# A change to a kernel

A Trainium2 kernel in Tile for eight cores. Each change is traced through the code before it is run; then its result is given, and at the end why.

## The inputs

From the reference program:

~~~python
D_MODEL = 2048
BATCH = 1
SEQ = 256
DEPTH = 1
HEAD_DIM = 64
N_NSA_HEADS = D_MODEL // (2 * HEAD_DIM)
N_NSA_KV = N_NSA_HEADS // 4
NSA_HPG = N_NSA_HEADS // N_NSA_KV
N_SB_HEADS = D_MODEL // (4 * HEAD_DIM)
N_FOX_HEADS = D_MODEL // (4 * HEAD_DIM)
MIX_WIDTH = (N_NSA_HEADS + N_SB_HEADS + N_FOX_HEADS) * HEAD_DIM
CMP_LEN = 32
CMP_STRIDE = 16
SLC_LEN = 64
SLC_TOPK = 8
WINDOW = 512
Q_BLOCK = 128
N_GROUPS = 4
EXPERTS_PER_GROUP = 4
N_EXPERTS = N_GROUPS * EXPERTS_PER_GROUP
INNER_TOPK = 2
D_FF_EXPERT = D_MODEL // 8
ALPHA = (2 * DEPTH) ** 0.25
BETA_INIT = (8 * DEPTH) ** -0.25
EPS = 1e-5
NEG_BIG = -1e30
SEL_BONUS = 1e6
NSA_Q_W = N_NSA_HEADS * HEAD_DIM
NSA_KV_W = N_NSA_KV * HEAD_DIM
SB_W = N_SB_HEADS * HEAD_DIM
FOX_W = N_FOX_HEADS * HEAD_DIM
PROJ_SIZES = (NSA_Q_W, NSA_KV_W, NSA_KV_W, NSA_KV_W, NSA_KV_W, NSA_KV_W, NSA_KV_W, 3 * N_NSA_HEADS, SB_W, SB_W, SB_W, FOX_W, FOX_W, FOX_W, N_FOX_HEADS)
V_PARTS = (2, 4, 6, 10, 13)
F32 = jnp.float32
~~~

The reference program's inputs, by name, type and shape, before any split over the cores:

~~~text
x: bfloat16 [1, 256, 2048]
w_in: bfloat16 [1, 2048, 5688]
cmp_pos_k: bfloat16 [1, 32, 64]
cmp_w1_k: bfloat16 [1, 32, 64, 64]
cmp_w2_k: bfloat16 [1, 64, 64]
cmp_pos_v: bfloat16 [1, 32, 64]
cmp_w1_v: bfloat16 [1, 32, 64, 64]
cmp_w2_v: bfloat16 [1, 64, 64]
fox_forget_bias: bfloat16 [1, 8]
norm_nsa: bfloat16 [1, 1024]
norm_sb: bfloat16 [1, 512]
norm_fox: bfloat16 [1, 512]
w_out: bfloat16 [1, 2048, 2048]
ln1_g: bfloat16 [1, 2048]
ln1_b: bfloat16 [1, 2048]
router_group_w: bfloat16 [1, 2048, 4]
router_group_b: bfloat16 [1, 4]
router_expert_w: bfloat16 [1, 2048, 16]
router_expert_b: bfloat16 [1, 16]
expert_w_gate: bfloat16 [1, 16, 2048, 256]
expert_w_up: bfloat16 [1, 16, 2048, 256]
expert_w_down: bfloat16 [1, 16, 256, 2048]
ln2_g: bfloat16 [1, 2048]
ln2_b: bfloat16 [1, 2048]
~~~

## The kernel

This version passes the check below. Parts that the changes do not touch are left out, as marked.

~~~python
import contextlib
import numpy as np
import ml_dtypes
from concourse import mybir, bass
BF = mybir.dt.bfloat16
F32 = mybir.dt.float32
ACT = mybir.ActivationFunctionType
ALU = mybir.AluOpType
AX = mybir.AxisListType
GROUP = [list(range(8))]
ALPHA = 2.0 ** 0.25
EPS = 1e-5
NEG = -1e30
CORES = ("core_a", "core_b", "hbm")
C_NQ, C_CK, C_CV, C_SK, C_SV, C_WK, C_WV, C_NG = 0, 1024, 1280, 1536, 1792, 2048, 2304, 2560
C_SBQ, C_SBK, C_SBV, C_FQ, C_FK, C_FV, C_FF = 2608, 3120, 3632, 4144, 4656, 5168, 5680
def input_shard_spec():
    return {
        "w_out": (None, None, CORES),
        "fox_forget_bias": (None, CORES),
        "norm_sb": (None, CORES),
        "norm_fox": (None, CORES),
        "expert_w_gate": (None, CORES, None, None),
        "expert_w_up": (None, CORES, None, None),
        "expert_w_down": (None, None, None, CORES),
    }
def _consts():
    p = np.arange(128)
    ident = np.eye(128)
# ... lines 30 to 42 left out
    iota1 = np.tile(np.arange(1, 129)[None, :], (128, 1))
    cb = np.concatenate([ident, causal, strict_t, u, nl, cmask.reshape(128, 32), iota1, valid], axis=1)
# ... lines 45 to 60 left out
def kernel(tc, ins, outs):
# ... lines 62 to 64 left out
    e3_d = nc.inline_tensor(e3_np, name="e3")
    cb_d = nc.inline_tensor(cb_np, name="cb")
    sl_d = nc.inline_tensor(sl_np, name="slopes")
    own_d = nc.inline_tensor(own_np, name="ownm")
    V, S, T, G = nc.vector, nc.scalar, nc.tensor, nc.gpsimd
    D = nc.sync
# ... lines 71 to 76 left out
    with contextlib.ExitStack() as st:
        pool = st.enter_context(tc.sbuf_pool(name="sb", bufs=1))
        pp = st.enter_context(tc.psum_pool(name="ps", bufs=2))
        st.enter_context(tc.manual_schedule(engines={mybir.EngineType.PE, mybir.EngineType.DVE, mybir.EngineType.Activation, mybir.EngineType.Pool}))
        def sb(shape, dt, name, tag=None):
            return pool.tile(shape, dt, name=name, tag=tag or name)
        def ps(shape, dt, tag):
            return pp.tile(shape, dt, name=tag, tag=tag)
        xs = sb([128, 2, 2048], BF, "xs", "big0")
        cb = sb([128, cb_np.shape[1]], BF, "cb")
        x_v = x_d.rearrange("(t p) c -> p t c", p=128)
        D.dma_start(out=xs[:, :, 0:1024], in_=x_v[:, :, 0:1024])
        D.dma_start(out=cb[:], in_=cb_d[:, :])
        D.dma_start(out=xs[:, :, 1024:2048], in_=x_v[:, :, 1024:2048])
        ident = cb[:, 0:128]
        causal = cb[:, 128:256]
        strict_t = cb[:, 256:384]
        cmask = cb[:, 640:672]
        iota1 = cb[:, 672:800]
        ub = cb[:, 384:512]
        cf = sb([128, 384], F32, "cf")
        ones2 = sb([128, 256], F32, "ones2")
        onesb = sb([128, 128], BF, "onesb")
        zb = sb([128, 512], BF, "zb")
        V.memset(zb[:], 0.0)
        def warm(n, N=256):
            wt = ps([128, 512], F32, "pp")
            for _ in range(n):
                T.matmul(wt[:, 0:N], zb[:, 0:128], zb[:, 0:N], start=True, stop=True)
        warm(18)
        validf = sb([128, 2], F32, "validf")
        epst = sb([128, 1], F32, "epst")
        hTv = sb([64, 4, 32], BF, "hTv")
        G.memset(hTv[:], 0.0)
        vc = sb([128, 4, 64], BF, "vc")
        G.memset(vc[:], 0.0)
        pc = sb([128, 2, 4, 32], BF, "pc")
        G.memset(pc[:], 0.0)
        G.memset(ones2[:, 0:128], 1.0)
        G.memset(ones2[:, 128:256], -1.0)
        G.memset(onesb[:], 1.0 / 1024)
        G.memset(epst[:], EPS)
        G.tensor_copy(cf[:, 0:128], ident)
        G.tensor_copy(cf[:, 128:384], cb[:, 384:640])
        G.tensor_copy(validf[:], cb[:, 800:802])
        identf, f_u, f_nl = cf[:, 0:128], cf[:, 128:256], cf[:, 256:384]
        f_one, f_none = ones2[:, 0:128], ones2[:, 128:256]
        def wdma(t_ap, cols, off):
            D.dma_start(out=t_ap, in_=w_in[:, :, bass.ds(off, cols)])
        w_q = sb([128, 16, 256], BF, "w_q", "wq")
        wdma(w_q[:], 256, C_NQ + grp * 256)
        w_k = sb([128, 16, 64], BF, "w_k")
        wdma(w_k[:], 64, C_SK + par * 512 + grp * 64)
        qT = sb([67, 4, 256], BF, "qT")
        kT = sb([67, 256], BF, "kT")
        kcT = sb([67, 16], BF, "kcT")
        qF = sb([67, 256], BF, "qF")
        kF = sb([67, 256], BF, "kF")
        e3 = sb([67, 3], F32, "e3")
        G.memset(qF[64:67, :], 1.0)
        D.dma_start(out=qT[64:67].rearrange("p h t -> p (h t)"), in_=sl_d[bass.ds(pid, 1), :, :].rearrange("a r c -> (a r) c"))
        D.dma_start(out=kT[64:67, :], in_=aug_d[:, 0:256])
        D.dma_start(out=kcT[64:67, :], in_=aug_d[:, 256:272])
        D.dma_start(out=e3[64:67, :], in_=e3_d[:, :])
# ... lines 141 to 145 left out
        D.dma_start(out=fb[:], in_=ins["fox_forget_bias"][0].partition_broadcast(128))
        own = sb([128, 34], F32, "own")
        D.dma_start(out=own[:], in_=own_d[bass.ds(pid, 1), :].rearrange("a c -> (a c)").partition_broadcast(128))
        def wload2(off0, off1, name, tag):
            t = sb([128, 16, 128], BF, name, tag)
            wdma(t[:, :, 0:64], 64, off0)
            wdma(t[:, :, 64:128], 64, off1)
            return t
# ... lines 154 to 159 left out
        for i, s in enumerate("kv"):
            for half in range(2):
                D.dma_start(out=cw1[half * 64:half * 64 + 64, i, :, :],
                            in_=ins["cmp_w1_" + s][0, half * 16:half * 16 + 16].rearrange("l d e -> d l e"))
            D.dma_start(out=cw2[:, i, :], in_=ins["cmp_w2_" + s][0])
        w_sb = wload2(C_SBQ + pid * 64, C_SBK + pid * 64, "w_sb", "wt1")
# ... lines 166 to 170 left out
        D.dma_start(out=ngc[0:64, :], in_=ins["norm_sb"][0].rearrange("(p o) -> p o", o=1))
        D.dma_start(out=ngc[64:128, :], in_=ins["norm_fox"][0].rearrange("(p o) -> p o", o=1))
        ngr = sb([8, 128], BF, "ngr")
        D.dma_start(out=ngr[:], in_=ins["norm_nsa"][0].rearrange("(k p) -> k p", p=128))
        w_o = sb([128, 2, 8, 256], BF, "w_o")
        wo_d = ins["w_out"][0]
        D.dma_start(out=w_o[:, 0], in_=wo_d[0:1024].rearrange("(r p) c -> p r c", p=128))
        D.dma_start(out=w_o[0:64, 1], in_=wo_d[1024:1536].rearrange("(r p) c -> p r c", p=64))
        xo = sb([128, 2, 256], BF, "xo")
        D.dma_start(out=xo[:], in_=x_v[:, :, bass.ds(pid * 256, 256)])
        D.dma_start(out=w_o[64:128, 1], in_=wo_d[1536:2048].rearrange("(r p) c -> p r c", p=64))
        def gate_dma(t_ap, src_ap):
            G.tensor_copy(t_ap, src_ap)
        xT = sb([128, 16, 256], BF, "xT", "big1")
        for kq in range(4):
            pt = ps([128, 4, 256], BF, "pt")
            for j in range(4):
                k = kq * 4 + j
                for tt in range(2):
                    T.transpose(pt[:, j, tt * 128:(tt + 1) * 128], xs[:, tt, k * 128:(k + 1) * 128], ident)
            if kq % 2 == 0:
                V.tensor_copy(xT[:, kq * 4:kq * 4 + 4, :], pt[:])
            else:
                S.copy(xT[:, kq * 4:kq * 4 + 4, :], pt[:])
        def projT(w, M=128, c0=0):
            acc = ps([128, 256], F32, "pp")
            for k in range(16):
                T.matmul(acc[0:M, :], w[:, k, c0:c0 + M], xT[:, k, :], start=(k == 0), stop=(k == 15))
            return acc
        def qk_pair(w, qd, kd):
            a = projT(w)
            V.tensor_scalar(qd, a[0:64, :], 0.125, None, op0=ALU.mult)
            S.copy(kd, a[64:128, :])
        def projN(w, c0, N):
            acc = ps([128, 2, 256], F32, "pp")
            for tt in range(2):
                for k in range(16):
                    T.matmul(acc[:, tt, 0:N], xT[:, k, tt * 128:(tt + 1) * 128], w[:, k, c0:c0 + N], start=(k == 0), stop=(k == 15))
            return acc
        for i in range(2):
            a = projT(w_q, 128, i * 128)
            V.tensor_scalar(qT[0:64, 2 * i], a[0:64], 0.125, None, op0=ALU.mult)
            S.mul(qT[0:64, 2 * i + 1], a[64:128], 0.125)
        a = projT(w_k, 64)
        S.copy(kT[0:64], a[0:64])
        nm = sb([128, 2, 4], F32, "nm")
        rs = sb([128, 2, 4], F32, "rs")
        PTs = []
        def scores(pr):
            sA = ps([128, 2, 256], F32, "sc")
            sB = ps([128, 2, 128], F32, "sc")
            for h in range(2):
                hh = 2 * pr + h
                T.matmul(sA[:, h, :], qT[:, hh, 128:256], kT[:, :], start=True, stop=False)
                T.matmul(sA[:, h, 128:256], ident, causal, start=False, stop=True)
            for h in range(2):
                hh = 2 * pr + h
                T.matmul(sB[:, h, :], qT[:, hh, 0:128], kT[:, 0:128], start=True, stop=False)
                T.matmul(sB[:, h, :], ident, causal, start=False, stop=True)
            P = sb([128, 6, 128], BF, f"P{pr}")
            V.reduce_max(nm[:, 1, 2 * pr:2 * pr + 2], sA[:], axis=AX.X, negate=True)
            V.reduce_max(nm[:, 0, 2 * pr:2 * pr + 2], sB[:], axis=AX.X, negate=True)
            for h in range(2):
                hh = 2 * pr + h
                S.activation(P[:, 2 + 2 * h:4 + 2 * h, :].rearrange("p a b -> p (a b)"), sA[:, h, :], ACT.Exp, bias=nm[:, 1, hh:hh + 1], accum_out=rs[:, 1, hh:hh + 1])
            for h in range(2):
                hh = 2 * pr + h
                S.activation(P[:, h, :], sB[:, h, :], ACT.Exp, bias=nm[:, 0, hh:hh + 1], accum_out=rs[:, 0, hh:hh + 1])
            return P
        def ptrans(pr, P):
            ptp = ps([128, 6, 128], BF, "pt")
            for i in range(6):
                T.transpose(ptp[:, i, :], P[:, i, :], ident)
            PT = sb([128, 6, 128], BF, f"PT{pr}")
            V.tensor_copy(PT[:, 0:3], ptp[:, 0:3])
            S.copy(PT[:, 3:6], ptp[:, 3:6])
            return PT
        def pv(PT):
            po = ps([128, 2, 2, 64], F32, "po")
            for h in range(2):
                T.matmul(po[:, 0, h, :], PT[:, h, :], v1[:, 0, :], start=True, stop=True)
            for h in range(2):
                T.matmul(po[:, 1, h, :], PT[:, 2 + 2 * h, :], v1[:, 0, :], start=True, stop=False)
                T.matmul(po[:, 1, h, :], PT[:, 3 + 2 * h, :], v1[:, 1, :], start=False, stop=True)
            return po
        a = projN(w_v1, 0, 77)
        P0 = scores(0)
# ... lines 258 to 262 left out
        V.tensor_copy(v1[:], a[:, :, 0:64])
        S.activation(gt[:], a[:, :, 64:76], ACT.Exp, scale=-1.0)
        V.tensor_tensor(fz[:], a[:, :, 76], fb[:].to_broadcast([128, 2]), op=ALU.add)
        S.activation(fa[:], fz[:], ACT.Abs)
        S.activation(fa[:], fa[:], ACT.Exp, scale=-1.0)
        S.activation(fa[:], fa[:], ACT.Ln, bias=1.0)
        V.tensor_scalar(gt[:], gt[:], 1.0, None, op0=ALU.add)
        V.reciprocal(gt[:], gt[:])
        V.tensor_scalar(fz[:], fz[:], -1.0, 0.0, op0=ALU.mult, op1=ALU.max)
        V.tensor_tensor(nlf[:], fz[:], fa[:], op=ALU.add)
        posT = sb([128, 32], F32, "posT")
        pst = ps([128, 32], BF, "pt")
        T.transpose(pst[:], posr[:].rearrange("l i d -> l (i d)"), ident[0:32, 0:32])
        V.tensor_copy(posT[:], pst[:])
# ... lines 277 to 279 left out
        P1 = scores(1)
# ... lines 281 to 285 left out
        cps = ps([67, 256], F32, "po")
# ... lines 287 to 300 left out
        G.tensor_scalar(c1[r3, 2], cbh[r3, 2], e3[r3, 2:3], None, op0=ALU.mult)
        G.tensor_tensor(c1[r3, 0], c1[r3, 0], c1[r3, 1], op=ALU.add)
        G.tensor_tensor(kF[r3], c1[r3, 0], c1[r3, 2], op=ALU.add)
        warm(8)
        PTs.append(ptrans(0, P0))
        hps = ps([64, 2, 16], F32, "po")
        for i in range(2):
            for l in range(16):
# ... lines 309 to 313 left out
        V.tensor_tensor(hg[:], hx[:], hx[:], op=ALU.mult)
        V.tensor_scalar(hg[:], hg[:], 0.044715, 1.0, op0=ALU.mult, op1=ALU.add)
        V.tensor_tensor(hg[:], hg[:], hx[:], op=ALU.mult)
        S.activation(hg[:], hg[:], ACT.Exp, scale=-2.0 * 0.7978845608028654)
        gtv = gt[:].rearrange("p t (h j) -> p t h j", j=3)
        gsel = sb([128, 2, 4], F32, "gsel")
        gsl2 = sb([128, 2, 4], F32, "gsl2")
        V.tensor_scalar(gsel[:], gtv[:, :, :, 1], own[:, 32:33], None, op0=ALU.mult)
        V.tensor_scalar(gsl2[:], gtv[:, :, :, 2], own[:, 33:34], None, op0=ALU.mult)
        V.tensor_tensor(gsel[:], gsel[:], gsl2[:], op=ALU.add)
        V.tensor_scalar(hg[:], hg[:], 1.0, None, op0=ALU.add)
        V.reciprocal(hg[:], hg[:])
        V.tensor_tensor(hT[:], hg[:, 0], hx[:, 0], op=ALU.mult)
        V.tensor_tensor(hTv[:, :, 0:15], hg[:, 1].unsqueeze(1).to_broadcast([64, 4, 15]), hx[:, 1].unsqueeze(1).to_broadcast([64, 4, 15]), op=ALU.mult)
        PTs.append(ptrans(1, P1))
        V.reciprocal(rs[:], rs[:])
        V.tensor_tensor(rs[:], rs[:], gsel[:], op=ALU.mult)
        qS = sb([64, 256], BF, "qS")
        kS = sb([64, 256], BF, "kS")
        qk_pair(w_sb, qS[:], kS[:])
        kps = ps([64, 16], F32, "po")
        vps = ps([128, 64], F32, "po")
        T.matmul(kps[:, 0:15], cw2[:, 0, :], hT[:], start=True, stop=True)
        T.matmul(vps[:], hTv[:].rearrange("p h n -> p (h n)"), cw2[:, 1, :], start=True, stop=True)
        V.tensor_copy(kcT[0:64, 0:15], kps[:, 0:15])
        for h in range(4):
            hp = slice(32 * h, 32 * h + 32)
            (V.tensor_copy if h % 2 else S.copy)(vc[hp, h, :], vps[hp, :])
        def zmm(t, final):
            T.matmul(t[:, 0:256], kS[:, 0:128], qS[:, :], start=True, stop=False)
            T.matmul(t[:, 0:128], ident, strict_t, start=False, stop=final)
            T.matmul(t[:, 256:384], kS[:, 128:256], qS[:, 128:256], start=True, stop=False)
            T.matmul(t[:, 256:384], ident, strict_t, start=False, stop=final)
        zA = ps([128, 384], F32, "sc")
        zmm(zA, True)
        sp = sb([128, 384], F32, "sp")
        sa = sb([128, 384], F32, "sa")
        S.activation(sa[:], zA[:], ACT.Abs)
        S.activation(sa[:], sa[:], ACT.Exp, scale=-1.0)
        S.activation(sa[:], sa[:], ACT.Ln, bias=1.0)
        on = sb([128, 2, 4, 64], F32, "on")
        for pr in range(2):
            po = pv(PTs[pr])
            hs = slice(2 * pr, 2 * pr + 2)
            V.tensor_tensor(on[:, :, hs], po[:], rs[:, :, hs].unsqueeze(3).to_broadcast([128, 2, 2, 64]), op=ALU.mult)
        sC = ps([128, 2, 4, 16], F32, "sc")
        for tt in range(2):
# ... lines 361 to 378 left out
        ptc = ps([128, 2, 128], BF, "pt")
        for tt in range(2):
            T.transpose(ptc[:, tt, :], pc[:, tt].rearrange("p h n -> p (h n)"), ident)
        V.tensor_copy(pcT[:], ptc[:])
        zB = ps([128, 384], F32, "sc")
# ... lines 384 to 386 left out
        poc = ps([128, 2, 4, 64], F32, "po")
        for tt in range(2):
# ... lines 389 to 394 left out
        oc = sb([128, 2, 4, 64], F32, "oc")
# ... lines 396 to 403 left out
        AG = "R p f -> S p R f"
        wgu = [sb([128, 16, 512], BF, f"wgu{e}") for e in range(2)]
        def egate(e, i, q, gate):
            gate_dma(wgu[e][0:1, 8 * q, 256 * i:256 * i + 1], gate)
        def eload(e, i, q):
            src = ins[("expert_w_gate", "expert_w_up")[i]][0, e].rearrange("(k p) c -> p k c", p=128)
            D.dma_start(out=wgu[e][:, 8 * q:8 * q + 8, 256 * i:256 * i + 256], in_=src[:, 8 * q:8 * q + 8])
        with tc.collective(replica_groups=GROUP, shared_outs=[ev1a[:], ev1b[:]], sems=2) as cc:
            pot = ps([128, 2, 256], BF, "pt")
# ... lines 413 to 418 left out
            pn = ps([128, 8], BF, "pt")
# ... lines 420 to 422 left out
            sF = ps([128, 384], F32, "sc")
# ... lines 424 to 429 left out
            PF = sb([128, 3, 128], BF, "PF")
# ... lines 431 to 442 left out
            pos_ = ps([128, 2, 64], F32, "po")
# ... lines 444 to 446 left out
            ptf = ps([128, 3, 128], BF, "pt")
            for i in range(3):
                T.transpose(ptf[:, i, :], PF[:, i, :], ident)
            PFT = sb([128, 3, 128], BF, "PFT")
# ... lines 451 to 457 left out
            pof = ps([128, 2, 64], F32, "po")
# ... lines 459 to 468 left out
            pob = ps([128, 256], BF, "pt")
# ... lines 470 to 484 left out
        rb = sb([128, 20], BF, "rb")
        lno = sb([128, 3, 256], BF, "lno")
        lgo = sb([2, 128], BF, "lgo")
        D.dma_start(out=rgw[:], in_=ins["router_group_w"][0].rearrange("(p k) c -> p k c", p=128))
        D.dma_start(out=rew[:], in_=ins["router_expert_w"][0].rearrange("(p k) c -> p k c", p=128))
        D.dma_start(out=gpk[:, 0, :], in_=ins["ln1_g"][0].rearrange("(p k) -> p k", p=128))
        D.dma_start(out=gpk[:, 1, :], in_=ins["ln1_b"][0].rearrange("(p k) -> p k", p=128))
        D.dma_start(out=lgo[:], in_=ins["ln1_g"][0, bass.ds(pid * 256, 256)].rearrange("(j p) -> j p", j=2))
        D.dma_start(out=ow[:, :, 0:4], in_=ins["router_group_w"][0, bass.ds(pid * 256, 256)].rearrange("(j p) c -> p j c", j=2))
        D.dma_start(out=ow[:, :, 4:20], in_=ins["router_expert_w"][0, bass.ds(pid * 256, 256)].rearrange("(j p) c -> p j c", j=2))
        D.dma_start(out=gbr[0:16, :], in_=ins["ln1_g"][0].rearrange("(k p) -> k p", p=128))
        D.dma_start(out=gbr[16:32, :], in_=ins["ln1_b"][0].rearrange("(k p) -> k p", p=128))
        D.dma_start(out=rb[:, 0:4], in_=ins["router_group_b"][0].partition_broadcast(128))
        D.dma_start(out=rb[:, 4:20], in_=ins["router_expert_b"][0].partition_broadcast(128))
        for i, nm_ in enumerate(("ln1_g", "ln1_b", "ln2_g")):
            D.dma_start(out=lno[:, i, :], in_=ins[nm_][0, bass.ds(pid * 256, 256)].partition_broadcast(128))
        gb2 = sb([2, 2048], BF, "gb2")
        D.dma_start(out=gb2[0:1, :], in_=ins["ln2_g"][0].unsqueeze(0))
        D.dma_start(out=gb2[1:2, :], in_=ins["ln2_b"][0].unsqueeze(0))
        ev1 = ev1b[:].bitcast(BF)
        for e, i, q in ((0, 0, 0), (0, 0, 1), (0, 1, 0), (0, 1, 1), (1, 0, 0)):
            eload(e, i, q)
        pgb = ps([128, 34], BF, "pt")
# ... lines 508 to 515 left out
        grw = sb([128, 2, 20, 16], F32, "grw")
        grs = sb([128, 2, 20], F32, "grs")
# ... lines 518 to 522 left out
        for i in range(2):
            G.tensor_tensor(grw[:, i], rwf[:], gpf[:, i, :].unsqueeze(1).to_broadcast([128, 20, 16]), op=ALU.mult)
        G.tensor_tensor(owf[:], ow[:], gof[:].unsqueeze(2).to_broadcast([128, 2, 20]), op=ALU.mult)
        xoT = ps([128, 2, 256], BF, "pt")
        for j in range(2):
            for tt in range(2):
                T.transpose(xoT[:, j, tt * 128:(tt + 1) * 128], xo[:, tt, j * 128:(j + 1) * 128], ident)
        xa = sb([128, 2, 256], F32, "xa")
        S.mul(xa[:], xoT[:], ALPHA)
        nsum = sb([128, 4, 512], BF, "nsum")
        nsq = sb([128, 4, 512], BF, "nsq")
        e1 = ev1a[:].rearrange("p (g b) t c -> p g b (t c)", b=2)
        nsv = nsum[:].rearrange("p g (t c) -> p (g t) c", c=256)
        nqv = nsq[:].rearrange("p g (t c) -> p (g t) c", c=256)
        for q in range(2):
            gs = slice(2 * q, 2 * q + 2)
            V.tensor_tensor(nsum[:, gs], e1[:, gs, 0], e1[:, gs, 1], op=ALU.add)
            if q == 0:
                S.activation(nsq[:, gs], nsum[:, gs], ACT.Square)
        V.tensor_tensor(nsq[:, 2:4], nsum[:, 2:4], nsum[:, 2:4], op=ALU.mult)
        warm(6)
        m0 = ps([128, 2, 256], F32, "pt")
        for j in range(2):
            for k in range(8):
                T.matmul(m0[:, j, :], w_o[:, 0, k, j * 128:(j + 1) * 128], nsv[:, k, :], start=(k == 0), stop=(k == 7))
        ssn = ps([128, 256], F32, "po")
        for k in range(8):
            T.matmul(ssn[:], onesb[:], nqv[:, k, :], start=(k == 0), stop=(k == 7))
        mine2 = [sb([128, 256], BF, f"mine2{t_}") for t_ in range(2)]
        ev2 = [sb([128, 8, 256], BF, f"ev2{t_}", ("cw1", "ev21")[t_]) for t_ in range(2)]
        mine3 = sb([128, 2, 26], F32, "mine3")
        ev3 = sb([128, 8, 52], F32, "ev3")
        ccol = sb([128, 2, 4, 2], F32, "ccol")
        crow = sb([2, 2, 512], BF, "crow")
        def wsums(e):
            pc_ = ps([128, 4, 2], F32, "po")
            for g4 in range(4):
                for k in range(16):
                    T.matmul(pc_[:, g4, :], wgu[e][:, k, g4 * 128:(g4 + 1) * 128], gbb[:, :, k], start=(k == 0), stop=(k == 15))
            V.tensor_copy(ccol[:, e], pc_[:])
        def wrows(e, groups):
            pr_ = ps([2, 512], F32, "pt")
            for g4 in groups:
                T.transpose(pr_[:, g4 * 128:(g4 + 1) * 128], ccol[:, e, g4, :], identf)
            if len(groups) == 4:
                V.tensor_copy(crow[:, e, :], pr_[:])
            else:
                cv, pv_ = (t.rearrange("p (i f c) -> p i f c", i=2, f=2)[:, :, groups[0]] for t in (crow[:, e, :], pr_[:]))
                V.tensor_copy(cv, pv_)
        def bcast(dst, col):
            T.matmul(dst, col.to_broadcast([128, 128]), identf, start=True, stop=True)
        with tc.collective(replica_groups=GROUP, shared_outs=[ev2[0][:], ev2[1][:], ev3[:]], sems=3) as cc:
            rinv = sb([128, 4], F32, "rinv")
            V.reduce_sum(rinv[:], ev1b[:, :, 128:132].rearrange("p r s -> p s r"), axis=AX.X)
            S.activation(rinv[:], rinv[:], ACT.Ln, bias=epst[:])
            S.activation(rinv[:], rinv[:], ACT.Exp, scale=-0.5)
            rinn = sb([128, 256], F32, "rinn")
            S.activation(rinn[:], ssn[:], ACT.Ln, bias=epst[:])
            S.activation(rinn[:], rinn[:], ACT.Exp, scale=-0.5)
            rbc = ps([128, 2, 2, 128], F32, "po")
            for sg_ in range(2):
                for tt in range(2):
                    bcast(rbc[:, sg_, tt, :], rinv[:, tt * 2 + sg_:tt * 2 + sg_ + 1])
            rT = sb([128, 2, 256], F32, "rT")
            V.tensor_tensor(rT[:], m0[:], rinn[:].unsqueeze(1).to_broadcast([128, 2, 256]), op=ALU.mult)
            V.tensor_tensor(rT[:], rT[:], xa[:], op=ALU.add)
            mj = []
            for j in range(2):
                m1 = ps([128, 256], F32, "sc")
                m2 = ps([128, 256], F32, "pp")
                for k in range(8):
                    T.matmul(m1[:], w_o[0:64, 1, k, j * 128:(j + 1) * 128], ev1[0:64, k, 0:256], start=(k == 0), stop=(k == 7))
                    T.matmul(m2[:], w_o[64:128, 1, k, j * 128:(j + 1) * 128], ev1[64:128, k, 0:256], start=(k == 0), stop=(k == 7))
                mj.append((m1, m2))
            rB = sb([128, 2, 256], F32, "rB", "on")
            S.copy(rB[:, 0], rbc[:, 0].rearrange("p t c -> p (t c)"))
            V.tensor_copy(rB[:, 1], rbc[:, 1].rearrange("p t c -> p (t c)"))
            tmp = sb([128, 2, 256], F32, "tmp", "oc")
            for j in range(2):
                m1, m2 = mj[j]
                V.tensor_tensor(tmp[:, 0], m1[:], rB[:, 0], op=ALU.mult)
                V.tensor_tensor(rT[:, j], rT[:, j], tmp[:, 0], op=ALU.add)
                V.tensor_tensor(tmp[:, 1], m2[:], rB[:, 1], op=ALU.mult)
                V.tensor_tensor(rT[:, j], rT[:, j], tmp[:, 1], op=ALU.add)
                S.mul(mine2[j][:], rT[:, j], gof[:, j:j + 1])
                inc = cc.remote_dma_broadcast_einops(ev2[j][:], mine2[j][:], remote_sem=cc.sems[j], repeat=AG)
                cc.wait_inc(cc.sems[j], inc, acquire=[ev2[j][:]])
            wsums(0)
            ptr = ps([128, 2, 256], F32, "pt")
            pl = ps([128, 2, 20], F32, "po")
            for j in range(2):
                for tt in range(2):
                    T.transpose(ptr[:, tt, j * 128:(j + 1) * 128], rT[:, j, tt * 128:(tt + 1) * 128], identf)
            for tt in range(2):
                for j in range(2):
                    T.matmul(pl[:, tt, :], rT[:, j, tt * 128:(tt + 1) * 128], owf[:, j, :], start=(j == 0), stop=(j == 1))
            r = sb([128, 2, 256], F32, "r")
            for tt in range(2):
                V.bn_stats(mine3[:, tt, 0:6], ptr[:, tt])
            V.tensor_copy(mine3[:, :, 6:26], pl[:])
            S.copy(r[:], ptr[:])
            inc = cc.remote_dma_broadcast_einops(ev3[:], mine3[:].rearrange("p t c -> p (t c)"), remote_sem=cc.sems[2], repeat=AG)
            cc.wait_inc(cc.sems[2], inc, acquire=[ev3[:]])
        V.reduce_sum(grs[:], grw[:], axis=AX.X)
        gb = ps([128, 40], F32, "po")
        T.matmul(gb[:], f_one, grs[:].rearrange("p i c -> p (i c)"), start=True, stop=True)
        GB = sb([128, 2, 20], F32, "GB")
        V.tensor_copy(GB[:, 0, :], gb[:, 0:20])
        V.tensor_tensor(GB[:, 1, :], gb[:, 20:40], rb[:], op=ALU.add)
        wd_d = ins["expert_w_down"][0].rearrange("e (f p) c -> p e f c", p=128)
        wd = [sb([128, 4, 2, 256], BF, f"wd{q}", f"wt{q}") for q in range(4)]
        for i, q in ((0, 1), (1, 0), (1, 1)):
            egate(1, i, q, mine3[0:1, 0, 0:1])
            eload(1, i, q)
        for q in range(4):
            gate_dma(wd[q][0:1, 0, 0, 0:1], mine3[0:1, 0, 0:1])
            D.dma_start(out=wd[q][:], in_=wd_d[:, 4 * q:4 * q + 4])
        murow = sb([2, 256], BF, "murow")
        G4 = [(0, 0), (1, 0), (0, 1), (1, 1)]
        acc = []
        for e in range(2):
            acc.append([ps([128, 2, 256], F32, "pp"), ps([128, 2, 256], F32, "sc")])
        def gu(e, f, i, j, first):
            for r_ in range(8):
                c0 = i * 256 + f * 128
                T.matmul(acc[e][f][:, i, :], wgu[e][:, 2 * r_ + j, c0:c0 + 128], ev2[j][:, r_, :], start=(first and r_ == 0 and i == 0), stop=False)
        def corr(e, f):
            for i in range(2):
                c0 = i * 256 + f * 128
                T.matmul(acc[e][f][:, i, :], crow[:, e, c0:c0 + 128], murow[:], start=False, stop=(i == 1))
        for j in range(2):
            for i, f in G4:
                gu(0, f, i, j, j == 0)
        def gu1(f, i, pcf):
            for j in range(2):
                for r_ in range(8):
                    k = 2 * r_ + j
                    w_ = wgu[1][:, k, i * 256 + f * 128:i * 256 + f * 128 + 128]
                    fst = i == 0 and j == 0 and r_ == 0
                    T.matmul(acc[1][f][:, i, :], w_, ev2[j][:, r_, :], start=fst, stop=False)
                    T.matmul(pcf[:, i, :], w_, gbb[:, :, k], start=fst, stop=(i == 1 and j == 1 and r_ == 7))
        pcf = ps([128, 2, 2], F32, "po")
        gu1(0, 0, pcf)
        gu1(0, 1, pcf)
        def ln_stats(ev, name, n):
            mv = sb([128, n, 2], F32, name + "mv")
            g = sb([128, n, 8, 6], F32, name + "g")
            V.tensor_copy(g[:], ev.rearrange("p r t c -> p t r c"))
            for tt in range(n):
                V.bn_aggr(mv[:, tt, :], g[:, tt].rearrange("p r c -> p (r c)"))
            rstd = sb([128, n], F32, name + "rstd")
            nmr = sb([128, n], F32, name + "nmr")
            lnv = sb([128, n], F32, name + "lnv")
            S.activation(lnv[:], mv[:, :, 1], ACT.Ln, bias=epst[:])
            S.activation(rstd[:], lnv[:], ACT.Exp, scale=-0.5)
            V.scalar_tensor_tensor(nmr[:], mv[:, :, 0], -1.0, rstd[:], op0=ALU.mult, op1=ALU.mult)
            return mv, lnv, rstd, nmr
        ev3v = ev3[:].rearrange("p r (t c) -> p r t c", t=2)
        mv, lnv, rstd, nmr = ln_stats(ev3v[:, :, :, 0:6], "l1", 2)
        ms = sb([128, 2, 2], F32, "ms")
        V.tensor_scalar(ms[:, :, 0], mv[:, :, 0], -1.0, None, op0=ALU.mult)
        S.activation(ms[:, :, 1], lnv[:], ACT.Exp, scale=0.5)
        lg = sb([128, 2, 20], F32, "lg")
        V.reduce_sum(lg[:], ev3v[:, :, :, 6:26].rearrange("p r t c -> p t c r"), axis=AX.X)
        for tt in range(2):
            V.scalar_tensor_tensor(lg[:, tt], lg[:, tt], rstd[:, tt:tt + 1], GB[:, 1, :], op0=ALU.mult, op1=ALU.add)
            V.scalar_tensor_tensor(lg[:, tt], GB[:, 0, :], nmr[:, tt:tt + 1], lg[:, tt], op0=ALU.mult, op1=ALU.add)
        gm = sb([128, 2], F32, "gm")
        oh = sb([128, 2, 4], F32, "oh")
        ge = sb([128, 2, 4], F32, "ge")
        gw = sb([128, 2], F32, "gw")
        V.reduce_max(gm[:], lg[:, :, 0:4], axis=AX.X)
        V.tensor_tensor(ge[:], lg[:, :, 0:4], gm[:].unsqueeze(2).to_broadcast([128, 2, 4]), op=ALU.subtract)
        V.tensor_scalar(oh[:], ge[:], 0.0, -1e30, op0=ALU.is_lt, op1=ALU.mult)
# ... lines 697 to 701 left out
        for tt in range(2):
# ... lines 703 to 720 left out
        for tt in range(2):
# ... lines 722 to 728 left out
        pms = ps([2, 256], F32, "pt")
        for tt in range(2):
# ... lines 731 to 733 left out
        for i in range(3):
            pB = ps([128, 256], F32, "pt")
            for tt in range(2):
                bcast(pB[:, tt * 128:(tt + 1) * 128], rows[:, tt, i:i + 1])
            (S.copy if i % 2 else V.tensor_copy)(B3[:, i], pB[:])
        wrows(0, range(4))
        ev4t = [sb([128, 2, 8, 256], BF, f"ev4{e}", ("wq", "big2")[e]) for e in range(2)]
        ev4 = [[ev4t[e][:, f] for f in range(2)] for e in range(2)]
        py = [ps([128, 256], F32, "po") for _ in range(2)]
        def down(e, f, tt):
            for rr in range(8):
                T.matmul(py[tt][:], ev4[e][f][:, rr, tt * 128:(tt + 1) * 128], wd[rr // 2][:, (rr % 2) * 2 + e, f, :],
                         start=(e == 0 and f == 0 and rr == 0), stop=(e == 1 and f == 1 and rr == 7))
        with tc.collective(replica_groups=GROUP, shared_outs=[ev4t[0][:], ev4t[1][:]], sems=4) as cc:
            def finish_expert(e, f):
                A = acc[e][f]
                sg = sb([128, 256], F32, f"sg{e}{f}", f"sg{f}")
                su = sb([128, 256], F32, f"su{e}{f}", f"su{f}")
                hid = sb([128, 256], BF, f"hid{e}{f}", f"hid{f}")
                V.tensor_tensor(sg[:], A[:, 0], B3[:, 0], op=ALU.mult)
                S.activation(sg[:], sg[:], ACT.Silu)
                V.tensor_tensor(su[:], A[:, 1], B3[:, 1 + e], op=ALU.mult)
                V.tensor_tensor(hid[:], su[:], sg[:], op=ALU.mult)
                s_ = cc.sems[2 * e + f]
                inc = cc.remote_dma_broadcast_einops(ev4[e][f], hid[:], remote_sem=s_, repeat=AG)
                cc.wait_inc(s_, inc, acquire=[ev4[e][f]])
            corr(0, 0)
            finish_expert(0, 0)
            corr(0, 1)
            finish_expert(0, 1)
            V.tensor_copy(ccol[:, 1, 0:3:2], pcf[:])
            wrows(1, (0, 2))
            pcf = ps([128, 2, 2], F32, "pt")
            gu1(1, 0, pcf)
            corr(1, 0)
            finish_expert(1, 0)
            gu1(1, 1, pcf)
            V.tensor_copy(ccol[:, 1, 1:4:2], pcf[:])
            down(0, 0, 0)
            wrows(1, (1, 3))
            down(0, 0, 1)
            corr(1, 1)
            finish_expert(1, 1)
            S.preload_act_table_set("natural_log_exp_and_others")
            down(0, 1, 0)
            down(0, 1, 1)
        G.tensor_copy(lnf[:], lno[:])
        ho = sb([128, 2, 256], F32, "ho")
        for tt in range(2):
            G.tensor_scalar(ho[:, tt], r[:, tt], rstd[:, tt:tt + 1], nmr[:, tt:tt + 1], op0=ALU.mult, op1=ALU.add)
            G.tensor_tensor(ho[:, tt], ho[:, tt], lnf[:, 0], op=ALU.mult)
            G.tensor_tensor(ho[:, tt], ho[:, tt], lnf[:, 1], op=ALU.add)
        r2 = sb([128, 2, 256], F32, "r2")
        mine5 = [sb([128, 134], F32, f"mine5{t_}") for t_ in range(2)]
        ev5 = [sb([128, 8, 134], F32, f"ev5{t_}") for t_ in range(2)]
        y = [sb([128, 2048], BF, f"y{t_}", ("y0", "nsum")[t_]) for t_ in range(2)]
        od = outs[0][0].rearrange("(t p) c -> p t c", p=128)
        with tc.collective(replica_groups=GROUP, shared_outs=[ev5[0][:], ev5[1][:]], sems=2) as cc:
            def send5(tt):
                V.scalar_tensor_tensor(r2[:, tt], ho[:, tt], ALPHA, py[tt][:], op0=ALU.mult, op1=ALU.add)
                V.bn_stats(mine5[tt][:, 128:134], r2[:, tt])
                V.tensor_tensor(mine5[tt][:, 0:128].bitcast(BF), r2[:, tt], lnf[:, 2], op=ALU.mult)
                inc = cc.remote_dma_broadcast_einops(ev5[tt][:], mine5[tt][:], remote_sem=cc.sems[tt], repeat=AG)
                cc.wait_inc(cc.sems[tt], inc, acquire=[ev5[tt][:]])
            for e, f, tt in ((1, 0, 0), (1, 1, 0)):
                down(e, f, tt)
            send5(0)
            down(1, 0, 1)
            down(1, 1, 1)
            send5(1)
        ms2 = sb([128, 2, 2], F32, "ms2")
        mrow2 = sb([2, 2, 128], BF, "mrow2")
        rs2 = []
        pfs = {}
        def stats2(tt):
            mv2, lnv2, rstd2, _ = ln_stats(ev5[tt][:, :, 128:134].unsqueeze(2), f"l2{tt}", 1)
            rs2.append(rstd2)
            V.tensor_scalar(ms2[:, tt, 0:1], mv2[:, :, 0], -1.0, None, op0=ALU.mult)
            S.activation(ms2[:, tt, 1:2], lnv2[:], ACT.Exp, scale=0.5)
            pm2 = ps([2, 128], F32, "po")
            T.transpose(pm2[:], ms2[:, tt, :], identf)
            V.tensor_copy(mrow2[:, tt], pm2[:])
        def ident_part(tt, qs):
            u = ev5[tt][:].bitcast(BF)[:, :, 0:256]
            for q in qs:
                pf = ps([128, 512], F32, ("pp", "sc", "pt", "pp")[q])
                T.matmul(pf[:], ident, u[:, 2 * q:2 * q + 2, :], start=True, stop=False)
                pfs[tt, q] = pf
        def row_part(tt):
            for q in range(4):
                T.matmul(pfs[tt, q][:], mrow2[:, tt], gb2[:, q * 512:q * 512 + 512], start=False, stop=True)
        def evac(tt, q):
            c = slice(q * 512, q * 512 + 512)
            if q % 2:
                V.tensor_scalar(y[tt][:, c], pfs[tt, q][:], rs2[tt][:, 0:1], None, op0=ALU.mult)
                D.dma_start(out=od[:, tt, c.start - 512:c.stop], in_=y[tt][:, c.start - 512:c.stop])
            else:
                S.mul(y[tt][:, c], pfs[tt, q][:], rs2[tt][:, 0:1])
        warm(10)
        ident_part(0, range(4))
        stats2(0)
        row_part(0)
        evac(0, 0)
        evac(0, 1)
        ident_part(1, range(3))
        stats2(1)
        evac(0, 2)
        evac(0, 3)
        ident_part(1, (3,))
        row_part(1)
        for q in range(4):
            evac(1, q)
~~~

## The check

Each version is built for the chip and then run in the instruction-level simulator with its race detector on. The run must end, and the outputs must be finite and agree with the reference within bounds. A version can fail by a data race, a semaphore race, a deadlock, NaN or inf, wrong values, a read of memory that it has not written, or a refusal by the build. The simulator fills memory that was never written with NaN and refuses most reads of bytes that still belong to an earlier tile. Tile gives a tile its slot at its first write; tiles of one tag take their slots in the order in which the code first writes them, while other ready work may be reordered; a deadlock over slots is found when the kernel is built.

## Change 1, to the kernel above

~~~diff
--- before.py
+++ after.py
@@ -86,8 +86,7 @@
         cb = sb([128, cb_np.shape[1]], BF, "cb")
         x_v = x_d.rearrange("(t p) c -> p t c", p=128)
         D.dma_start(out=xs[:, :, 0:1024], in_=x_v[:, :, 0:1024])
-        D.dma_start(out=cb[:], in_=cb_d[:, :])
-        D.dma_start(out=xs[:, :, 1024:2048], in_=x_v[:, :, 1024:2048])
+        D.dma_start(out=cb[:, 0:128], in_=cb_d[:, 0:128])
         ident = cb[:, 0:128]
         causal = cb[:, 128:256]
         strict_t = cb[:, 256:384]
@@ -125,6 +124,8 @@
             D.dma_start(out=t_ap, in_=w_in[:, :, bass.ds(off, cols)])
         w_q = sb([128, 16, 256], BF, "w_q", "wq")
         wdma(w_q[:], 256, C_NQ + grp * 256)
+        D.dma_start(out=xs[:, :, 1024:2048], in_=x_v[:, :, 1024:2048])
+        D.dma_start(out=cb[:, 128:], in_=cb_d[:, 128:])
         w_k = sb([128, 16, 64], BF, "w_k")
         wdma(w_k[:], 64, C_SK + par * 512 + grp * 64)
         qT = sb([67, 4, 256], BF, "qT")
@@ -182,16 +183,17 @@
         def gate_dma(t_ap, src_ap):
             G.tensor_copy(t_ap, src_ap)
         xT = sb([128, 16, 256], BF, "xT", "big1")
-        for kq in range(4):
+        def xtrans(kq):
             pt = ps([128, 4, 256], BF, "pt")
             for j in range(4):
                 k = kq * 4 + j
                 for tt in range(2):
                     T.transpose(pt[:, j, tt * 128:(tt + 1) * 128], xs[:, tt, k * 128:(k + 1) * 128], ident)
-            if kq % 2 == 0:
-                V.tensor_copy(xT[:, kq * 4:kq * 4 + 4, :], pt[:])
-            else:
-                S.copy(xT[:, kq * 4:kq * 4 + 4, :], pt[:])
+            V.tensor_copy(xT[:, kq * 4:kq * 4 + 2, :], pt[:, 0:2])
+            S.copy(xT[:, kq * 4 + 2:kq * 4 + 4, :], pt[:, 2:4])
+        xtrans(0)
+        xtrans(1)
+        warm(8)
         def projT(w, M=128, c0=0):
             acc = ps([128, 256], F32, "pp")
             for k in range(16):
@@ -207,10 +209,17 @@
                 for k in range(16):
                     T.matmul(acc[:, tt, 0:N], xT[:, k, tt * 128:(tt + 1) * 128], w[:, k, c0:c0 + N], start=(k == 0), stop=(k == 15))
             return acc
+        aq = [ps([128, 256], F32, "pp") for _ in range(2)]
+        for half in range(2):
+            if half:
+                xtrans(2)
+                xtrans(3)
+            for i in range(2):
+                for k in range(8 * half, 8 * half + 8):
+                    T.matmul(aq[i][:], w_q[:, k, i * 128:i * 128 + 128], xT[:, k, :], start=(k == 0), stop=(k == 15))
         for i in range(2):
-            a = projT(w_q, 128, i * 128)
-            V.tensor_scalar(qT[0:64, 2 * i], a[0:64], 0.125, None, op0=ALU.mult)
-            S.mul(qT[0:64, 2 * i + 1], a[64:128], 0.125)
+            V.tensor_scalar(qT[0:64, 2 * i], aq[i][0:64], 0.125, None, op0=ALU.mult)
+            S.mul(qT[0:64, 2 * i + 1], aq[i][64:128], 0.125)
         a = projT(w_k, 64)
         S.copy(kT[0:64], a[0:64])
         nm = sb([128, 2, 4], F32, "nm")
@@ -237,13 +246,16 @@
                 hh = 2 * pr + h
                 S.activation(P[:, h, :], sB[:, h, :], ACT.Exp, bias=nm[:, 0, hh:hh + 1], accum_out=rs[:, 0, hh:hh + 1])
             return P
-        def ptrans(pr, P):
+        def ptrans(pr, P, split=True):
             ptp = ps([128, 6, 128], BF, "pt")
             for i in range(6):
                 T.transpose(ptp[:, i, :], P[:, i, :], ident)
             PT = sb([128, 6, 128], BF, f"PT{pr}")
-            V.tensor_copy(PT[:, 0:3], ptp[:, 0:3])
-            S.copy(PT[:, 3:6], ptp[:, 3:6])
+            if split:
+                V.tensor_copy(PT[:, 0:3], ptp[:, 0:3])
+                S.copy(PT[:, 3:6], ptp[:, 3:6])
+            else:
+                V.tensor_copy(PT[:], ptp[:])
             return PT
         def pv(PT):
             po = ps([128, 2, 2, 64], F32, "po")
@@ -325,7 +337,7 @@
         V.reciprocal(hg[:], hg[:])
         V.tensor_tensor(hT[:], hg[:, 0], hx[:, 0], op=ALU.mult)
         V.tensor_tensor(hTv[:, :, 0:15], hg[:, 1].unsqueeze(1).to_broadcast([64, 4, 15]), hx[:, 1].unsqueeze(1).to_broadcast([64, 4, 15]), op=ALU.mult)
-        PTs.append(ptrans(1, P1))
+        PTs.append(ptrans(1, P1, False))
         V.reciprocal(rs[:], rs[:])
         V.tensor_tensor(rs[:], rs[:], gsel[:], op=ALU.mult)
         qS = sb([64, 256], BF, "qS")
@@ -545,9 +557,6 @@
         for j in range(2):
             for k in range(8):
                 T.matmul(m0[:, j, :], w_o[:, 0, k, j * 128:(j + 1) * 128], nsv[:, k, :], start=(k == 0), stop=(k == 7))
-        ssn = ps([128, 256], F32, "po")
-        for k in range(8):
-            T.matmul(ssn[:], onesb[:], nqv[:, k, :], start=(k == 0), stop=(k == 7))
         mine2 = [sb([128, 256], BF, f"mine2{t_}") for t_ in range(2)]
         ev2 = [sb([128, 8, 256], BF, f"ev2{t_}", ("cw1", "ev21")[t_]) for t_ in range(2)]
         mine3 = sb([128, 2, 26], F32, "mine3")
@@ -577,36 +586,38 @@
             S.activation(rinv[:], rinv[:], ACT.Ln, bias=epst[:])
             S.activation(rinv[:], rinv[:], ACT.Exp, scale=-0.5)
             rinn = sb([128, 256], F32, "rinn")
+            rbc = ps([128, 256], F32, "po")
+            for tt in range(2):
+                for sg_ in range(2):
+                    T.matmul(rbc[64 * sg_:64 * sg_ + 64, tt * 128:(tt + 1) * 128], rinv[:, tt * 2 + sg_:tt * 2 + sg_ + 1].to_broadcast([128, 64]), identf, start=True, stop=True)
+            rB = sb([128, 256], BF, "rB")
+            ev1s = sb([128, 8, 256], BF, "ev1s", "big0")
+            V.tensor_copy(rB[:], rbc[:])
+            for q in range(2):
+                ks = slice(4 * q, 4 * q + 4)
+                V.tensor_tensor(ev1s[:, ks, :], ev1[:, ks, 0:256], rB[:].unsqueeze(1).to_broadcast([128, 4, 256]), op=ALU.mult)
+            ssn = ps([128, 256], F32, "po")
+            for k in range(8):
+                T.matmul(ssn[:], onesb[:], nqv[:, k, :], start=(k == 0), stop=(k == 7))
             S.activation(rinn[:], ssn[:], ACT.Ln, bias=epst[:])
             S.activation(rinn[:], rinn[:], ACT.Exp, scale=-0.5)
-            rbc = ps([128, 2, 2, 128], F32, "po")
-            for sg_ in range(2):
-                for tt in range(2):
-                    bcast(rbc[:, sg_, tt, :], rinv[:, tt * 2 + sg_:tt * 2 + sg_ + 1])
+            V.reduce_sum(grs[:], grw[:], axis=AX.X)
             rT = sb([128, 2, 256], F32, "rT")
             V.tensor_tensor(rT[:], m0[:], rinn[:].unsqueeze(1).to_broadcast([128, 2, 256]), op=ALU.mult)
             V.tensor_tensor(rT[:], rT[:], xa[:], op=ALU.add)
-            mj = []
+            gb = ps([128, 40], F32, "po")
+            T.matmul(gb[:], f_one, grs[:].rearrange("p i c -> p (i c)"), start=True, stop=True)
+            GB = sb([128, 2, 20], F32, "GB")
             for j in range(2):
-                m1 = ps([128, 256], F32, "sc")
-                m2 = ps([128, 256], F32, "pp")
+                mj = ps([128, 256], F32, ("sc", "pp")[j])
                 for k in range(8):
-                    T.matmul(m1[:], w_o[0:64, 1, k, j * 128:(j + 1) * 128], ev1[0:64, k, 0:256], start=(k == 0), stop=(k == 7))
-                    T.matmul(m2[:], w_o[64:128, 1, k, j * 128:(j + 1) * 128], ev1[64:128, k, 0:256], start=(k == 0), stop=(k == 7))
-                mj.append((m1, m2))
-            rB = sb([128, 2, 256], F32, "rB", "on")
-            S.copy(rB[:, 0], rbc[:, 0].rearrange("p t c -> p (t c)"))
-            V.tensor_copy(rB[:, 1], rbc[:, 1].rearrange("p t c -> p (t c)"))
-            tmp = sb([128, 2, 256], F32, "tmp", "oc")
-            for j in range(2):
-                m1, m2 = mj[j]
-                V.tensor_tensor(tmp[:, 0], m1[:], rB[:, 0], op=ALU.mult)
-                V.tensor_tensor(rT[:, j], rT[:, j], tmp[:, 0], op=ALU.add)
-                V.tensor_tensor(tmp[:, 1], m2[:], rB[:, 1], op=ALU.mult)
-                V.tensor_tensor(rT[:, j], rT[:, j], tmp[:, 1], op=ALU.add)
+                    T.matmul(mj[:], w_o[:, 1, k, j * 128:(j + 1) * 128], ev1s[:, k, :], start=(k == 0), stop=(k == 7))
+                V.tensor_tensor(rT[:, j], rT[:, j], mj[:], op=ALU.add)
                 S.mul(mine2[j][:], rT[:, j], gof[:, j:j + 1])
                 inc = cc.remote_dma_broadcast_einops(ev2[j][:], mine2[j][:], remote_sem=cc.sems[j], repeat=AG)
                 cc.wait_inc(cc.sems[j], inc, acquire=[ev2[j][:]])
+            V.tensor_copy(GB[:, 0, :], gb[:, 0:20])
+            V.tensor_tensor(GB[:, 1, :], gb[:, 20:40], rb[:], op=ALU.add)
             wsums(0)
             ptr = ps([128, 2, 256], F32, "pt")
             pl = ps([128, 2, 20], F32, "po")
@@ -623,12 +634,6 @@
             S.copy(r[:], ptr[:])
             inc = cc.remote_dma_broadcast_einops(ev3[:], mine3[:].rearrange("p t c -> p (t c)"), remote_sem=cc.sems[2], repeat=AG)
             cc.wait_inc(cc.sems[2], inc, acquire=[ev3[:]])
-        V.reduce_sum(grs[:], grw[:], axis=AX.X)
-        gb = ps([128, 40], F32, "po")
-        T.matmul(gb[:], f_one, grs[:].rearrange("p i c -> p (i c)"), start=True, stop=True)
-        GB = sb([128, 2, 20], F32, "GB")
-        V.tensor_copy(GB[:, 0, :], gb[:, 0:20])
-        V.tensor_tensor(GB[:, 1, :], gb[:, 20:40], rb[:], op=ALU.add)
         wd_d = ins["expert_w_down"][0].rearrange("e (f p) c -> p e f c", p=128)
         wd = [sb([128, 4, 2, 256], BF, f"wd{q}", f"wt{q}") for q in range(4)]
         for i, q in ((0, 1), (1, 0), (1, 1)):
@@ -661,9 +666,6 @@
                     fst = i == 0 and j == 0 and r_ == 0
                     T.matmul(acc[1][f][:, i, :], w_, ev2[j][:, r_, :], start=fst, stop=False)
                     T.matmul(pcf[:, i, :], w_, gbb[:, :, k], start=fst, stop=(i == 1 and j == 1 and r_ == 7))
-        pcf = ps([128, 2, 2], F32, "po")
-        gu1(0, 0, pcf)
-        gu1(0, 1, pcf)
         def ln_stats(ev, name, n):
             mv = sb([128, n, 2], F32, name + "mv")
             g = sb([128, n, 8, 6], F32, name + "g")
@@ -757,17 +759,20 @@
                 s_ = cc.sems[2 * e + f]
                 inc = cc.remote_dma_broadcast_einops(ev4[e][f], hid[:], remote_sem=s_, repeat=AG)
                 cc.wait_inc(s_, inc, acquire=[ev4[e][f]])
+            pcf = ps([128, 2, 2], F32, "pt")
+            gu1(0, 0, pcf)
             corr(0, 0)
             finish_expert(0, 0)
             corr(0, 1)
             finish_expert(0, 1)
+            gu1(0, 1, pcf)
             V.tensor_copy(ccol[:, 1, 0:3:2], pcf[:])
-            wrows(1, (0, 2))
             pcf = ps([128, 2, 2], F32, "pt")
             gu1(1, 0, pcf)
+            wrows(1, (0, 2))
+            gu1(1, 1, pcf)
             corr(1, 0)
             finish_expert(1, 0)
-            gu1(1, 1, pcf)
             V.tensor_copy(ccol[:, 1, 1:4:2], pcf[:])
             down(0, 0, 0)
             wrows(1, (1, 3))
@@ -801,17 +806,22 @@
             down(1, 0, 1)
             down(1, 1, 1)
             send5(1)
-        ms2 = sb([128, 2, 2], F32, "ms2")
         mrow2 = sb([2, 2, 128], BF, "mrow2")
-        rs2 = []
+        G.tensor_scalar(gb2[0:1, :], gb2[0:1, :], -1.0, None, op0=ALU.mult)
         pfs = {}
-        def stats2(tt):
-            mv2, lnv2, rstd2, _ = ln_stats(ev5[tt][:, :, 128:134].unsqueeze(2), f"l2{tt}", 1)
-            rs2.append(rstd2)
-            V.tensor_scalar(ms2[:, tt, 0:1], mv2[:, :, 0], -1.0, None, op0=ALU.mult)
-            S.activation(ms2[:, tt, 1:2], lnv2[:], ACT.Exp, scale=0.5)
+        mv2 = sb([128, 2, 2], F32, "mv2")
+        lnv2 = sb([128, 2], F32, "lnv2")
+        g2 = sb([128, 2, 8, 6], F32, "g2")
+        rstd2 = sb([128, 2], F32, "rstd2")
+        def stats_a(tt):
+            V.tensor_copy(g2[:, tt], ev5[tt][:, :, 128:134])
+            V.bn_aggr(mv2[:, tt, :], g2[:, tt].rearrange("p r c -> p (r c)"))
+            S.activation(lnv2[:, tt:tt + 1], mv2[:, tt, 1:2], ACT.Ln, bias=epst[:])
+            S.activation(mv2[:, tt, 1:2], lnv2[:, tt:tt + 1], ACT.Exp, scale=0.5)
+            S.activation(rstd2[:, tt:tt + 1], lnv2[:, tt:tt + 1], ACT.Exp, scale=-0.5)
+        def stats_b(tt):
             pm2 = ps([2, 128], F32, "po")
-            T.transpose(pm2[:], ms2[:, tt, :], identf)
+            T.transpose(pm2[:], mv2[:, tt, :], identf)
             V.tensor_copy(mrow2[:, tt], pm2[:])
         def ident_part(tt, qs):
             u = ev5[tt][:].bitcast(BF)[:, :, 0:256]
@@ -825,18 +835,20 @@
         def evac(tt, q):
             c = slice(q * 512, q * 512 + 512)
             if q % 2:
-                V.tensor_scalar(y[tt][:, c], pfs[tt, q][:], rs2[tt][:, 0:1], None, op0=ALU.mult)
+                V.tensor_scalar(y[tt][:, c], pfs[tt, q][:], rstd2[:, tt:tt + 1], None, op0=ALU.mult)
                 D.dma_start(out=od[:, tt, c.start - 512:c.stop], in_=y[tt][:, c.start - 512:c.stop])
             else:
-                S.mul(y[tt][:, c], pfs[tt, q][:], rs2[tt][:, 0:1])
-        warm(10)
+                S.mul(y[tt][:, c], pfs[tt, q][:], rstd2[:, tt:tt + 1])
+        warm(8)
         ident_part(0, range(4))
-        stats2(0)
+        stats_a(0)
+        stats_b(0)
         row_part(0)
+        stats_a(1)
         evac(0, 0)
         evac(0, 1)
         ident_part(1, range(3))
-        stats2(1)
+        stats_b(1)
         evac(0, 2)
         evac(0, 3)
         ident_part(1, (3,))
~~~

### Trace

1. The diff in order.
   - Loads: the single `cb` DMA becomes `cb[:, 0:128]`. The second half of `xs` and `cb[:, 128:]` move to after `wdma(w_q...)`.
   - `xtrans`: both engines evacuate each "pt" tile, and a `warm(8)` is added on "pp".
   - `aq`: two "pp" accumulators, filled in two halves of k.
   - `ptrans`: gains a `split` flag, and P1 uses the one-copy path.
   - Second collective: `rbc` becomes [128, 256] on "po", `rB` is bf16 under its own tag, and `ev1s` takes tag "big0". `ssn`, `grs`, `gb` and `GB` move in. One K=128 chain per j replaces two K=64 chains.
   - Experts: the first `pcf` moves from "po" to "pt", and `gu1`/`wrows` are reordered.
   - Final norm: `mv2`, `lnv2`, `g2`, `rstd2`; row 0 of `gb2` is negated on GpSimd; `stats_a`/`stats_b`.

2. Loads: who writes `cb`, and where in the code? `_consts` is partly left out, but its concatenation is printed: five 128-column blocks (0 to 639), cmask 640 to 671, iota1 672 to 799, valid from 800. The new early DMA writes columns 0 to 127 only, which is `ident`.

3. Are columns 128 and up read before their new DMA? The unchanged lines after `G.memset(epst[:], EPS)` are:
   - `G.tensor_copy(cf[:, 0:128], ident)`: columns 0 to 127, written by the early DMA.
   - `G.tensor_copy(cf[:, 128:384], cb[:, 384:640])`: 256 columns, not covered by it.
   - `G.tensor_copy(validf[:], cb[:, 800:802])`: 2 columns, not covered by it.

   All three stand before `def wdma`. The new `D.dma_start(out=cb[:, 128:], ...)` stands after `wdma(w_q[:], 256, ...)`, hence after them in the trace.

4. Could the dependency tracker put the DMA first anyway? Tile derives its edges from the access history as instructions are traced. When the two copies are traced, `cb` has a single writer, for columns 0 to 127, so no edge exists from a write of 384 to 639 or 800 to 801. When the later DMA is traced, those copies are earlier readers of its bytes, so it receives a write-after-read edge and waits for them. The order is therefore fixed the wrong way round, and not left to chance. It is no data race, since an edge orders the two accesses.

5. What do the copies read? `cb` has a tag and slot of its own, `sb([128, cb_np.shape[1]], BF, "cb")`, with no other printed user, and its slot exists from the early DMA on. The bytes at 384 to 639 and 800 to 801 have had no write, so they hold the simulator's fill, NaN. The copies put that into `f_u`, `f_nl` and `validf`. Their consumers are in left-out lines, but the reads themselves already break the check.

   Direct uses of `causal`, `strict_t` and `cmask` come after the late DMA in the code and are ordered behind it. The `xs` half is also safe: its first reader, `xtrans(2)`, is traced after its DMA.

6. `aq` and "pp", two slots: `warm(18)`, `warm(8)`, `aq[0]`, `aq[1]`, then `projT(w_k)`. The warm tiles have no reader and free after their matmuls. First trip: k = 0 starts each bank. Middle: k = 8 follows `xtrans(2)` and `xtrans(3)` on "pt". Last: k = 15 stops. The accumulators sit in different banks, so neither start clears the other's bits. `projT(w_k)` waits for the reads of `aq[0]`, which need nothing later from PE.

7. `xtrans` lets VectorE and ScalarE read one 2 KiB bank, and the Trainium skill's PSUM page counts read against read as a collision. Tile serializes two engines on one bank of a tensor, which closes it. The P1 path of `ptrans` writes all six blocks with one copy.

8. `rbc`: for sg_ = 0 the output is partitions 0 to 63, for sg_ = 1 it is 64 to 127, and element (m, n) equals rinv[n]. Each is a single matmul; a later start clears bits and not data. The halves match `w_o[0:64, 1]` and `w_o[64:128, 1]`, so the K=128 chain sums both normalized terms. `ev1s` is 4 KiB in the 8 KiB "big0" slot of `xs`. Whether another tile holds that tag stands in left-out lines and stays open.

9. "po" order: `rbc`, `ssn`, `gb`, `pc_`, `pl`. `gb` takes the slot of `rbc` after the copy to `rB`; `pc_` takes that of `ssn` after the Ln; `pl` needs `gb` freed by the two `GB` copies, which precede the `wsums(0)` copy on VectorE. There is no cycle.

10. "pt" in the expert phase: `pcf` first, its second tile, then `pr_` for groups (0, 2). That third tile needs the first `pcf` freed by the copy to `ccol`, issued earlier on VectorE and dependent only on `gu1(0, 0)` and `gu1(0, 1)`. `corr(1, 0)` reads columns 0 and 256 of `crow`, groups 0 and 2, written before it. For i = 1 no start is given, so the columns whose bits the i = 0 start cleared are overwritten.

11. Final norm: row 0 of `mrow2` is now +mean and row 0 of `gb2` is now -g, so their product keeps its sign. The variance is overwritten by the standard deviation only after Ln has read it. The last "pp" tile, `pfs[1, 3]`, needs `evac(0, 3)`, issued on VectorE after a copy that waits only for the transpose in `stats_b(1)`, itself ahead on PE. This closes.

12. Weighing: the reads in step 3 happen on every schedule and near the start, with the ordering edge pointing from the reads to the late DMA. The forecast is a read of never-written memory. NaN further on would be its consequence, and is the main alternative label. The open tag in step 8 lies much later and is only possible.

Verdict before the run: it reads memory that it has not written, or goes out of bounds (chance of passing: 3 in 100).

### Result

The version read memory that it had not written, or went out of bounds.

~~~text
concourse.bass_interp.WorkerFailure: Worker process crashed during simulation: 1 (exit code 1), 2 (exit code 1), 3 (exit code 1), 4 (exit code 1), 5 (exit code 1), 6 (exit code 1), 7 (exit code 1), 8 (exit code 1)
Worker 1 raised RuntimeError: Attempt to read data for sbuf tensor cb_106 (id: 7) accessed memory that's uninitialized
(The other workers' errors are in this exception's `raised`, and on stderr.)
~~~

## Trying a fix

Step 3 found it, and steps 4 and 5 hold. `cb_106` is the tile `cb`; worker 1 is one of eight that failed. The Pool copies of columns 384 to 639 and 800 to 801 must be traced after the late `cb[:, 128:]` DMA, which keeps the early load small.

~~~diff
--- before.py
+++ after.py
@@ -117,6 +117,4 @@
         G.memset(epst[:], EPS)
         G.tensor_copy(cf[:, 0:128], ident)
-        G.tensor_copy(cf[:, 128:384], cb[:, 384:640])
-        G.tensor_copy(validf[:], cb[:, 800:802])
         identf, f_u, f_nl = cf[:, 0:128], cf[:, 128:256], cf[:, 256:384]
         f_one, f_none = ones2[:, 0:128], ones2[:, 128:256]
@@ -127,4 +125,6 @@
         D.dma_start(out=xs[:, :, 1024:2048], in_=x_v[:, :, 1024:2048])
         D.dma_start(out=cb[:, 128:], in_=cb_d[:, 128:])
+        G.tensor_copy(cf[:, 128:384], cb[:, 384:640])
+        G.tensor_copy(validf[:], cb[:, 800:802])
         w_k = sb([128, 16, 64], BF, "w_k")
         wdma(w_k[:], 64, C_SK + par * 512 + grp * 64)
~~~

Both copies now get a read-after-write edge from the late DMA. All printed uses of `causal`, `strict_t` and `cmask` already follow it, and no printed line between the old and new places reads `f_u`, `f_nl` or `validf`. No tile or byte is added. Pool waits there, but the DMA needs nothing from Pool, so no cycle arises. The main risk is a second fault later, in the rewritten collective or expert phase, hidden by the early stop. Chance of passing: 88 in 100.

The patched version passed the check.

The patched version passed, so both reads now follow their write and the check found nothing behind the first stop; no chip ran it. It cures the fault and keeps the split load. Pool's later work, from `G.memset(qF[64:67, :], 1.0)` on, now queues behind copies that wait for the late DMA. Loading columns 384 to 639 and 800 to 801 early as well would be another cure.

## Why change 1 failed

Tile builds dependencies from the accesses traced so far, so a read gets a wait only for writes traced before it; a write traced later is made to follow the read. Before the change, the single full-width `cb` DMA was traced ahead of every read of `cb` and protected these copies.

A chip would be harmed too. By the code's order the copies would take whatever SBUF held, and `f_u`, `f_nl` and `validf` would be built from it (chip not run).

The trace in hindsight. The forecast before the run was right. Steps 3 to 5 decided it, and their column counts hold when recounted.

Step 5 says the copies "put that into `f_u`, `f_nl` and `validf`". In the simulator they put nothing there: the run stopped on the refused read of `cb`. The fix section's "steps 4 and 5 hold" is too wide by that one sentence.

The patched version's pass settles, for the simulator, the doubt over tag "big0" in step 8, and supports steps 6 and 9 to 11, whose lines the patch leaves alone. Steps 2, 5 and 8 marked their left-out lines.

To carry over. When a load is split and part of it is moved later in a Tile kernel, list every read that needs the moved columns' data, the unchanged ones included, and check that it is traced after the new DMA, since a read traced before its write gets no wait for it.
